# A change to a kernel

A Trainium2 kernel in Tile for eight cores. Each change is traced through the code before it is run; then its result is given, and at the end why.

## The inputs

From the reference program:

~~~python
D_MODEL = 1024
BATCH = 1
SEQ = 512
DEPTH = 1
GLA_HEADS = 4
GLA_DK = 64
GLA_DV = 128
GLA_LOWRANK = 16
GLA_TAU = 16.0
GLA_CHUNK = 64
MOBA_HEADS = 8
MOBA_DH = 64
MOBA_BLOCK = 256
MOBA_TOPK = 3
MOBA_QCHUNK = 128
REL_BUCKETS = 32
REL_MAX_DIST = 128
MEM_LEN = 256
MEM_HEADS = 4
MEM_DH = 128
N_GROUPS = 4
EXPERTS_PER_GROUP = 8
N_EXPERTS = N_GROUPS * EXPERTS_PER_GROUP
TOPK_IN_GROUP = 2
D_EXPERT = 512
MOE_BLOCK = 128
EPS = 1e-6
GLA_QK = GLA_HEADS * GLA_DK
GLA_V = GLA_HEADS * GLA_DV
MOBA_W = MOBA_HEADS * MOBA_DH
MEM_W = MEM_HEADS * MEM_DH
IN_SPLITS = (GLA_QK, GLA_QK, GLA_V, GLA_V, GLA_LOWRANK, MOBA_W, MOBA_W, MOBA_W, D_MODEL, D_MODEL)
D_IN = sum(IN_SPLITS)
SPLIT_POINTS = tuple(sum(IN_SPLITS[:i + 1]) for i in range(len(IN_SPLITS) - 1))
kernel_name = 'hybrid_gla_moba_hmoe_block'
_drawn_inputs = setup_float32
def setup_float32(seed: int = 0) -> dict:
    key = jax.random.key(0)
    ks = jax.random.split(key, 26)
    f32 = jnp.float32
    L = DEPTH
    def nrm(k, shape, scale):
        return jax.random.normal(k, shape, f32) * scale
    def gain(k, shape):
        return 1.0 + 0.02 * jax.random.normal(k, shape, f32)
    return {
        'x': nrm(ks[0], (BATCH, SEQ, D_MODEL), 1.0),
        'mem': nrm(ks[1], (BATCH, MEM_LEN, D_MODEL), 1.0),
        'g_mem': gain(ks[2], (D_MODEL,)),
        'rel_bias': nrm(ks[3], (REL_BUCKETS, MOBA_HEADS), 0.5),
        'g_mix': gain(ks[4], (L, D_MODEL)),
        'w_in': nrm(ks[5], (L, D_MODEL, D_IN), D_MODEL ** -0.5),
        'w_alpha_up': nrm(ks[6], (L, GLA_LOWRANK, GLA_QK), GLA_LOWRANK ** -0.5),
        'b_alpha': nrm(ks[7], (L, GLA_QK), 0.1),
        'g_gla_head': gain(ks[8], (L, GLA_HEADS, GLA_DV)),
        'w_proj_gla': nrm(ks[9], (L, GLA_V, D_MODEL), GLA_V ** -0.5),
        'w_proj_moba': nrm(ks[10], (L, MOBA_W, D_MODEL), MOBA_W ** -0.5),
        'w_out': nrm(ks[11], (L, D_MODEL, D_MODEL), D_MODEL ** -0.5),
        'g_cross': gain(ks[12], (L, D_MODEL)),
        'w_cq': nrm(ks[13], (L, D_MODEL, MEM_W), D_MODEL ** -0.5),
        'w_ckv': nrm(ks[14], (L, D_MODEL, 2 * MEM_W), D_MODEL ** -0.5),
        'w_co': nrm(ks[15], (L, MEM_W, D_MODEL), MEM_W ** -0.5),
        'g_moe': gain(ks[16], (L, D_MODEL)),
        'w_router_group': nrm(ks[17], (L, D_MODEL, N_GROUPS), D_MODEL ** -0.5),
        'b_router_group': nrm(ks[18], (L, N_GROUPS), 0.01),
        'w_router_expert': nrm(ks[19], (L, D_MODEL, N_EXPERTS), D_MODEL ** -0.5),
        'b_router_expert': nrm(ks[20], (L, N_EXPERTS), 0.01),
        'w_exp_gate': nrm(ks[21], (L, N_EXPERTS, D_MODEL, D_EXPERT), D_MODEL ** -0.5),
        'w_exp_up': nrm(ks[22], (L, N_EXPERTS, D_MODEL, D_EXPERT), D_MODEL ** -0.5),
        'w_exp_down': nrm(ks[23], (L, N_EXPERTS, D_EXPERT, D_MODEL), D_EXPERT ** -0.5),
        'g_final': gain(ks[24], (D_MODEL,)),
    }
def setup_float32(seed=0):
    import zlib
    import numpy as np
    out = dict(_drawn_inputs(seed))
    spreads = {}
    factors = {'g_mem': 6.391,
     'g_gla_head': 3.826,
     'g_cross': 8.0,
     'b_router_group': 22.688,
     'b_router_expert': 26.8,
     'g_final': 8.145,
     'g_moe': 8.0}
    for name, (base, spread) in spreads.items():
        noise = np.random.default_rng([zlib.crc32(name.encode()), seed]).standard_normal(out[name].shape)
        drawn = base * np.exp(spread * noise) if base else spread * noise
        out[name] = __import__('jax').numpy.asarray(drawn.astype(out[name].dtype))
    for name, factor in factors.items():
        out[name] = (out[name] * factor).astype(out[name].dtype)
    return out
def setup_inputs():
    return {k: jnp.asarray(v).astype(jnp.bfloat16) for k, v in setup_float32(0).items()}
~~~

## The kernel

This version passes the check below. Parts that the changes do not touch are left out, as marked.

~~~python
import contextlib
import math
import ml_dtypes
import numpy as np
import concourse.bass as bass
import concourse.tile as tile
from concourse import mybir
BF = mybir.dt.bfloat16
F32 = mybir.dt.float32
F32R = mybir.dt.float32r
I32 = mybir.dt.int32
U16 = mybir.dt.uint16
AF = mybir.ActivationFunctionType
ALU = mybir.AluOpType
AX = mybir.AxisListType
ds = bass.ds
EPS = 1e-6
GROUPS = [list(range(8))]
W8 = ("core_a", "core_b", "hbm")
W4 = ("core_a", "core_b")
NPRE = (2, 2)
BIG = 1e30
def input_shard_spec():
    return {
        "b_alpha": (None, W4),
        "w_alpha_up": (None, None, W4),
        "g_gla_head": (None, W4, "hbm"),
        "rel_bias": (None, W8),
        "w_ckv": (None, None, W8),
        "w_exp_gate": (None, W8, None, None),
        "w_exp_up": (None, W8, None, None),
        "w_exp_down": (None, W8, None, None),
    }
def _consts():
    c = np.zeros((128, 704), np.float32)
    k = np.arange(128)
    c[:, 0:128] = np.eye(128)
    c[:, 128:256] = (k[:, None] < k[None, :])
    same = (k[:, None] // 64) == (k[None, :] // 64)
    c[:, 256:384] = same & (k[:, None] <= k[None, :])
    c[:, 384:448] = np.arange(1, 65)[None, :]
    for b in range(4):
        c[k, 448 + 64 * b + 16 * b + k % 16] = 1.0
    return c.astype(ml_dtypes.bfloat16)
def _bucket_onehot():
    j = np.arange(640)
    d = 511 - j
    n = np.maximum(d, 0)
    nf = np.maximum(n, 1).astype(np.float32)
    large = 16 + (np.log(nf / np.float32(16)) / np.float32(math.log(8.0)) * np.float32(16)).astype(np.int32)
    large = np.minimum(large, 31)
    b = np.where(n < 16, n, large)
    e = np.zeros((33, 640), np.float32)
    ok = d >= 0
    e[b[ok], j[ok]] = 1.0
    e[32, ~ok] = 1.0
    return e.astype(ml_dtypes.bfloat16)
def kernel(tc, ins, outs, dbg=None):
    nc = tc.nc
    with contextlib.ExitStack() as ctx:
        ctx.enter_context(tc.manual_schedule(engines={mybir.EngineType.PE, mybir.EngineType.Activation, mybir.EngineType.DVE}))
        _body(ctx, tc, nc, ins, outs[0], dbg)
def _body(ctx, tc, nc, ins, out, dbg):
    V, A, G, P, S = nc.vector, nc.scalar, nc.gpsimd, nc.tensor, nc.sync
    pers = ctx.enter_context(tc.sbuf_pool(name="pers", bufs=1))
    ps = ctx.enter_context(tc.psum_pool(name="ps", bufs=8))
    def T(pool, shape, dt, name, tag=None):
        return pool.tile(shape, dt, name=name, tag=tag or name)
    def PS(shape, dt=F32, tag="b"):
        return ps.tile(shape, dt, name=tag, tag=tag, bufs=7 if tag == "b" else 1)
    def dump(name, ap):
        if dbg is not None and name in dbg:
            nc.sync.dma_start(dbg[name][:], ap)
    def after(inst, prev):
        tc.add_manual_dep(inst.ins, prev.ins.name, mybir.DependencyInfo(mybir.DependencyClass.NoSync, mybir.DependencyReason.DATA),
                          reason="activation table order")
    A.preload_act_table_set("natural_log_exp_and_others")
    pid = nc.partition_id()
    h2 = pid // 2
    cdram = nc.inline_tensor(_consts(), name="cst_in")
    edram = nc.inline_tensor(_bucket_onehot(), name="oneh_in")
    exa = ctx.enter_context(tc.sbuf_pool(name="exa", bufs=1))
    mid_cm = tc.sbuf_pool(name="mid", bufs=1, side="right")
    mid = mid_cm.__enter__()
    early_cm = tc.sbuf_pool(name="early", bufs=1)
    early = early_cm.__enter__()
    xs = T(early, [128, 4, 1024], BF, "xs", "xs")
    xd = ins["x"][0, :, :].rearrange("(i p) d -> p i d", p=128)
    for i in range(4):
        S.dma_start(xs[:, i, :], xd[:, i, :])
    gm8 = T(early, [8, 128], BF, "gm8")
    A.dma_start(gm8[:], ins["g_mix"][0, :].rearrange("(k p) -> k p", p=128))
    cb = T(pers, [128, 704], BF, "cb")
    A.dma_start(cb[:], cdram[:])
    rb = T(early, [33, 1], BF, "rb")
    V.memset(rb[32:33, :], -BIG)
    A.dma_start(rb[0:32, :], ins["rel_bias"][:])
    oneh = T(early, [33, 640], BF, "oneh")
    A.dma_start(oneh[:], edram[:])
    rows = T(early, [48, 128], BF, "rows")
    V.memset(rows[:], 0.0)
    wau_b = T(early, [80, 64], BF, "wau_b")
    G.dma_start(wau_b[64:80, :], ins["w_alpha_up"][0, :, :])
    G.dma_start(rows[40:41, 0:64], ins["b_alpha"][:])
    G.dma_start(rows[41:42, 0:64], ins["g_gla_head"][0, :, :])
    G.dma_start(rows[32:40, :], ins["g_mem"][:].rearrange("(k p) -> k p", p=128))
    for n, nm in enumerate(["g_cross", "g_moe"]):
        G.dma_start(rows[8 * n + 8:8 * n + 16, :], ins[nm][0, :].rearrange("(k p) -> k p", p=128))
    win = ins["w_in"][0, :, :].rearrange("(k p) c -> p k c", p=128)
    def wload(dst, off, n):
        S.dma_start(dst, win[:, :, ds(off, n)] if not isinstance(off, int) else win[:, :, off:off + n])
    wA = T(early, [128, 8, 128], BF, "wA")
    wB = T(early, [128, 8, 128], BF, "wB")
# ... lines 114 to 122 left out
    mems = T(early, [128, 2, 1024], BF, "mems")
    S.dma_start(mems[:], ins["mem"][0, :, :].rearrange("(i p) d -> p i d", p=128))
    wload(wV[:, :, 0:64], pid * 64 + 512, 64)
    wload(wV[:, :, 64:128], (h2 * 4 + 1 - pid) * 64 + 512, 64)
    wload(wV[:, :, 128:192], pid * 64 + 2576, 64)
    wck = T(early, [128, 8, 128], BF, "wck")
    xo = T(pers, [64, 1024], BF, "xo")
    wp = T(mid, [128, 8, 1024], BF, "wp")
    wo = T(mid, [128, 8, 1024], BF, "wo")
    wod = ins["w_out"][0, :, :].rearrange("(k p) n -> p k n", p=128)
    wcq = T(mid, [128, 8, 512], BF, "wcq")
    wco = T(mid, [128, 4, 1024], BF, "wco")
    wr = T(pers, [128, 8, 36], BF, "wr")
    brow = T(pers, [64, 36], BF, "brow")
    G.dma_start(brow[:, 0:4], ins["b_router_group"][:].to_broadcast([64, 4]))
    G.dma_start(brow[:, 4:36], ins["b_router_expert"][:].to_broadcast([64, 32]))
    gfr = T(pers, [128, 512], BF, "gfr")
    for n in range(2):
        G.dma_start(gfr[n * 64:n * 64 + 64, :], ins["g_final"][n * 512:(n + 1) * 512].unsqueeze(0).to_broadcast([64, 512]))
    wge = [T(exa, [128, 8, 512], BF, f"wge{e}") for e in range(NPRE[0])]
    wue = [T(exa, [128, 8, 512], BF, f"wue{e}") for e in range(NPRE[1])]
    wde = []
    def eload(e, which):
        t, nm = {"g": (wge, "w_exp_gate"), "u": (wue, "w_exp_up"), "d": (wde, "w_exp_down")}[which]
        S.dma_start(t[e][:], ins[nm][0, e, :, :].rearrange("(k p) n -> p k n", p=128))
    skb = T(early, [128, 640], F32, "skb", "O")
    skd = nc.dram_tensor("skew_scratch", [128, 640], F32)
    bfull = T(early, [128, 512], F32, "bfull", "bfull")
    def late_loads():
        S.dma_start(skd[:], skb[:])
        wload(wDE[:], pid * 256 + 3088, 256)
        S.dma_start(wck[:], ins["w_ckv"][0, :, :].rearrange("(k p) c -> p k c", p=128))
        S.dma_start(xo[:], ins["x"][0, ds(pid * 64, 64), :])
        S.dma_start(bfull[:], bass.AP(skd[:].tensor, 127, [[639, 128], [1, 512]]))
        for m, nm in enumerate(("w_proj_gla", "w_proj_moba")):
            for b in range(4):
                S.dma_start(wp[:, 4 * m + b, :], ins[nm][0, :, :].rearrange("(r b a) n -> b r a n", r=8, b=4)[b])
        for q in range(2):
            S.dma_start(wo[:, 4 * q:4 * q + 4, :], wod[:, 4 * q:4 * q + 4, :])
        S.dma_start(wcq[:], ins["w_cq"][0, :, :].rearrange("(k p) n -> p k n", p=128))
        S.dma_start(wco[:], ins["w_co"][0, :, :].rearrange("(k p) n -> p k n", p=128))
        S.dma_start(wr[:, :, 0:4], ins["w_router_group"][0, :, :].rearrange("(k p) n -> p k n", p=128))
        S.dma_start(wr[:, :, 4:36], ins["w_router_expert"][0, :, :].rearrange("(k p) n -> p k n", p=128))
        for e in range(2):
            if e < NPRE[0]:
                eload(e, "g")
            if e < NPRE[1]:
                eload(e, "u")
    onesb = T(pers, [128, 128], BF, "onesb")
    V.memset(onesb[:], 1.0)
    onesf = T(pers, [128, 128], F32, "onesf")
    V.memset(onesf[:], 1.0)
    onesr = T(pers, [128, 128], F32R, "onesr")
    V.tensor_copy(onesr[:], onesf[:])
    epst = T(pers, [128, 1], F32, "epst")
    V.memset(epst[:], EPS)
    idb = cb[:, 0:128]
    ub = cb[:, 128:256]
    idft = T(pers, [128, 128], F32, "idft")
    idf = idft[:]
    mskf = T(early, [128, 128], F32, "mskf")
    G.tensor_copy(mskf[:], cb[:, 256:384])
    sind = cb[:, 448:704].rearrange("p (b m) -> p b m", b=4)
    pairm = T(pers, [128, 128], F32, "pairm")
    for a in range(2):
        for b in range(2):
            G.tensor_copy(pairm[64 * a:64 * a + 64, 64 * b:64 * b + 64], cb[64 * a:64 * a + 64, 64 * a:64 * a + 64])
    wz = T(early, [128, 512], BF, "wz", "ssb")
    V.memset(wz[:], 0.0)
    def warm(n, wsrc=cb):
        pw = PS([128, 512])
        for i in range(n):
            P.matmul(pw[:], onesb[:], wsrc[:, 0:512], start=True, stop=True)
    def rstd_of(dst, src, n):
        parts = dst.shape[0]
        A.activation(dst, src, AF.Ln, bias=epst[0:parts, :], scale=1.0 / n)
        return A.activation(dst, dst, AF.Exp, scale=-0.5)
    warm(6, wz)
    vec = T(pers, [128, 48], F32, "vec")
    ss = T(early, [128, 6], F32, "ss")
    rs = T(early, [128, 6], F32, "rs")
    junk = T(early, [128, 1024], BF, "junk")
    junk2 = T(early, [128, 1024], BF, "junk2", "ks")
    def sumsq_a(col, src):
        A.activation(junk[:], src, AF.Square, accum_out=ss[:, col:col + 1])
    pv = PS([128, 8], BF)
    P.transpose(pv[:], gm8[:], idb[0:8, 0:8])
    sumsq_a(0, xs[:, 0, :])
    A.copy(vec[:, 0:8], pv[:])
    V.scalar_tensor_tensor(junk2[:], xs[:, 1, :], 1.0, xs[:, 1, :], op0=ALU.mult, op1=ALU.mult, accum_out=ss[:, 1:2])
    sumsq_a(2, xs[:, 2, :])
    V.tensor_copy(idft[:], idb)
    rbb = T(early, [33, 128], BF, "rbb")
    V.tensor_copy(rbb[:], rb[:].to_broadcast([33, 128]))
    xh = T(early, [128, 8, 512], BF, "xh")
    xl = T(early, [128, 8, 512], BF, "xl")
    pts = [PS([128, 2, 512], BF) for _ in range(4)]
    for i in range(4):
        for k in range(8):
            P.transpose(pts[k // 2][:, k % 2, i * 128:(i + 1) * 128], xs[:, i, k * 128:(k + 1) * 128], idb)
    pbk = [PS([128, 320]) for _ in range(2)]
    for n in range(2):
        P.matmul(pbk[n][:], rbb[:], oneh[:, n * 320:(n + 1) * 320], start=True, stop=True)
    KO = (0, 2, 4, 6, 1, 3, 5, 7)
    for k in KO:
        pt = pts[k // 2][:, k % 2, :]
        A.activation(xh[:, k, :], pt, AF.Copy, scale=vec[:, k:k + 1])
        V.scalar_tensor_tensor(xl[:, k, :], pt, vec[:, k:k + 1], xh[:, k, :], op0=ALU.mult, op1=ALU.subtract)
        if k == 4:
            A.copy(skb[:, 0:320], pbk[0][:])
            V.tensor_copy(skb[:, 320:640], pbk[1][:])
    late_loads()
    sumsq_a(3, xs[:, 3, :])
    rstd_of(rs[:, 0:4], ss[:, 0:4], 1024)
    def mmk(pp, w, m, k, n):
        P.matmul(pp[0:m, :], w[:, k, :], (xh, xl)[n][:, k, :], start=(k == 0 and n == 0), stop=(k == 7 and n == 1))
    pC = PS([128, 512], tag="q")
    pA = PS([128, 512])
# ... lines 241 to 243 left out
    def go(n, pp, w, m, seq):
        for _ in range(n):
            if seq:
                k, t = seq.pop(0)
                P.matmul(pp[0:m, :], w[:, k, :], (xh, xl)[t][:, k, :], start=(k == 0 and t == 0), stop=(k == 7 and t == 1))
    for j in range(9):
        go(2, pC, wC, 80, seqC)
        if j > 0:
            go(2, pA, wA, 128, seqA)
        if j == 6:
            prb = PS([128, 512])
            for i in range(4):
                P.matmul(prb[:, i * 128:(i + 1) * 128], rs[:, i:i + 1].to_broadcast([128, 128]), idf, start=True, stop=True)
            A.copy(rbc[:], prb[:])
            pv = PS([128, 48], BF)
# ... lines 259 to 278 left out
    A.activation(lab[:], pal[:], AF.Abs, bias=ba)
    A.activation(lab[:], lab[:], AF.Exp, scale=-1.0)
    A.activation(lab[:], lab[:], AF.Ln, bias=1.0)
    sr = T(early, [64, 512], F32, "sr")
    A.activation(sr[:], ra[0:64, :], AF.Exp, scale=-1.0)
    A.activation(sr[:], sr[:], AF.Ln, bias=1.0)
    A.activation(sr[:], sr[:], AF.Exp, scale=-1.0)
    G.tensor_tensor(sr[:], sr[:], ra[0:64, :], op=ALU.mult)
    la = T(early, [64, 512], F32, "la")
# ... lines 288 to 298 left out
    def vproj(i):
        pvv = PS([128, 192])
        for k in range(8):
            for n, xx in enumerate((xh, xl)):
                P.matmul(pvv[:], xx[:, k, i * 128:(i + 1) * 128], wV[:, k, :], start=(k == 0 and n == 0),
                         stop=(k == 7 and n == 1))
        A.activation(vg[:, i, :], pvv[:, 0:128], AF.Copy, scale=rs[:, i:i + 1])
        A.activation(vm[:, i, 0:64], pvv[:, 128:192], AF.Copy, scale=rs[:, i:i + 1])
    PT = T(early, [128, 4, 512], F32, "PT", "xs")
    ssb_ = T(early, [128, 4, 512], F32, "ssb", "ssb")
    ssb = [ssb_[:, i, :] for i in range(4)]
    nmx = T(early, [128, 4], F32, "nmx")
    def score(i):
        n = (i + 1) * 128
        pss = PS([128, 512])
        P.matmul(pss[:, 0:n], qs[64:128, i * 128:(i + 1) * 128], ks[64:128, 0:n], start=True, stop=True)
        V.tensor_tensor(ssb[i][:, 0:n], pss[:, 0:n], bfull[:, 512 - n:512], op=ALU.add)
        V.tensor_reduce(nmx[:, i:i + 1], ssb[i][:, 0:n], axis=AX.X, op=ALU.max, negate=True)
        A.activation(ssb[i][:, 0:n], ssb[i][:, 0:n], AF.Exp, bias=nmx[:, i:i + 1])
    def ptrans(i):
        ppt = PS([128, 4, 128])
        for j in range(i + 1):
            P.transpose(ppt[:, j, :], ssb[i][:, j * 128:(j + 1) * 128], idf)
        dst = PT[:, 0:i + 1, i * 128:(i + 1) * 128]
        if i % 2 == 0:
            A.copy(dst, ppt[:, 0:i + 1, :])
        else:
            V.tensor_copy(dst, ppt[:, 0:i + 1, :])
    t1 = T(early, [64, 8, 64], F32, "t1")
# ... lines 328 to 333 left out
    vproj(0)
    V.tensor_tensor(t1[:], bb[:], bb[:, :, 31:32].to_broadcast([64, 8, 64]), op=ALU.subtract)
    score(3)
    A.activation(e1[:], fl(t1), AF.Exp, scale=1.0 / 16)
    A.activation(e2[:], fl(t1), AF.Exp, scale=-1.0 / 16)
    V.tensor_tensor(t2[:], bb[:], bb[:, :, 63:64].to_broadcast([64, 8, 64]), op=ALU.subtract)
    vproj(1)
    V.tensor_tensor(e1[:], e1[:], qs[0:64, :], op=ALU.mult)
    V.tensor_tensor(e2[:], e2[:], ks[0:64, :], op=ALU.mult)
    A.activation(e4[:], fl(t2), AF.Exp, scale=-1.0 / 16)
    score(2)
    G.tensor_tensor(e4[:], e4[:], ks[0:64, :], op=ALU.mult)
    A.activation(fl(e3), fl(bb), AF.Exp, scale=1.0 / 16)
# ... lines 347 to 379 left out
    def gate(n, ks_):
        if n not in pzs:
            pzs[n] = PS([128, 512])
        for k in ks_:
            for m in range(2):
                P.matmul(pzs[n][:], wDE[:, k, n * 128:(n + 1) * 128], (xh, xl)[m][:, k, :], start=(k == 0 and m == 0),
                         stop=(k == 7 and m == 1))
    def gate_mul(n):
        zv = zsend[:, :, n, :]
        V.tensor_tensor(zv, pzs[n][:].rearrange("p (s c) -> p s c", s=8), rbc[:].rearrange("p (s c) -> p s c", s=8), op=ALU.mult)
        A.activation(zv, zv, AF.Exp, scale=-1.0)
    def gate_fin(n):
        zv = zsend[:, :, n, :]
        A.activation(zv, zv, AF.Ln, bias=1.0)
        A.activation(zv, zv, AF.Exp, scale=-1.0)
# ... lines 395 to 440 left out
    HQ = [(slice(q * 256, q * 256 + 256), slice(q * 4, q * 4 + 4)) for q in range(2)]
    gate_mul(1)
    for c, _ in HQ:
        A.activation(rcm[:, c], pom[64:128, c], AF.Ln)
    for c, _ in HQ:
# ... lines 446 to 452 left out
    def xchg(dst, src, **kw):
        with tc.collective(replica_groups=GROUPS, shared_outs=[dst], sems=1) as cc:
            (r,) = cc.sems
            inc = cc.remote_dma_broadcast_einops(dst, src, remote_sem=r, **kw)
            cc.wait_inc(r, inc, acquire=[dst])
    fsac = lambda t: t.rearrange("p s a c -> p s (a c)")
    with tc.collective(replica_groups=GROUPS, shared_outs=[orecv[:], zrecv[:]], sems=2) as cc:
        cc.remote_dma_broadcast_einops(fsac(orecv[:]), fsac(osend[:]), remote_sem=cc.sems[0], rearrange="R (b a) S c -> S (R a) b c", sizes={"a": 16})
        cc.remote_dma_broadcast_einops(fsac(zrecv[:]), fsac(zsend[:]), remote_sem=cc.sems[1], rearrange="R p S c -> S p R c")
        for i, dst in enumerate((orecv[:], fsac(zrecv[:]))):
            cc.wait_inc(cc.sems[i], 16, acquire=[dst])
    pmb = PS([128, 256])
    for i in range(2):
# ... lines 466 to 488 left out
    early_cm.__exit__(None, None, None)
    late = ctx.enter_context(tc.sbuf_pool(name="late", bufs=1, reuse_waits="tile"))
    wge += [T(late, [128, 8, 512], BF, f"wge{e}") for e in range(NPRE[0], 4)]
    wue += [T(late, [128, 8, 512], BF, f"wue{e}") for e in range(NPRE[1], 4)]
    wde += [T(late, [128, 4, 1024], BF, f"wde{e}") for e in range(4)]
    def hold(tiles, src):
        for t in tiles:
            G.tensor_copy(t[0:1, 0, 0:1], src)
# ... lines 497 to 499 left out
    for w, e in early_w:
        eload(e, w)
    def L(shape, dt, name):
        return T(late, shape, dt, name)
    HF = (slice(0, 4), slice(4, 8))
    def splith(dst, src, sl):
        A.copy(dst[0][:, sl, :], src)
        V.tensor_tensor(dst[1][:, sl, :], src, dst[0][:, sl, :], op=ALU.subtract)
    def tokmm(dst, w, cts, ks_, src, first, last):
        for j, ct in enumerate(cts):
            for k in ks_:
                for n in range(2):
                    P.matmul(dst[:, j, :], w[:, k, ct * 128:(ct + 1) * 128], src[n][:, k, :], start=(first and ct == cts[0] and k == ks_[0] and n == 0),
                             stop=(last and k == ks_[-1] and n == 1), skip_group_check=True)
    def gbc(n):
        return vec[:, 8 * n:8 * n + 8].unsqueeze(2).to_broadcast([128, 8, 64])
# ... lines 516 to 524 left out
    for h in HF:
        pg = PS([128, 4, 64])
        pm = PS([128, 4, 64])
        for j in range(4):
# ... lines 529 to 533 left out
            for c in range(4):
                for n in range(2):
                    f, l = (c == 0 and n == 0), (c == 3 and n == 1)
                    P.matmul(pm[:, j, :], wp[:, 4 + c, cs], orecv[:, c, 2 + n, :], start=f, stop=l)
        V.tensor_tensor(mg[:, h, :], pg[:], zall[:, h, :], op=ALU.mult)
# ... lines 539 to 541 left out
    for h in range(2):
        tokmm(px[h], wo, range(4 * h, 4 * h + 4), range(0, 4), mgs, False, False)
    x1 = L([128, 8, 64], F32, "x1")
    x1g = L([128, 8, 64], F32, "x1g")
    x1s = (L([128, 8, 64], BF, "x1h"), L([128, 8, 64], BF, "x1l"))
    sq1 = L([128, 8, 64], F32R, "sq1")
    for a, h in enumerate(HF):
        tokmm(px[a], wo, range(h.start, h.stop), range(4, 8), mgs, False, True)
        V.tensor_tensor(x1g[:, h, :], px[a][:], gbc(1)[:, h, :], op=ALU.mult)
        splith(x1s, x1g[:, h, :], h)
        A.activation(sq1[:, h, :], px[a][:], AF.Square)
        A.copy(x1[:, h, :], px[a][:])
    dump("x1", x1[:])
    pq = PS([128, 4, 64])
    pn = PS([128, 4, 64])
    tokmm(pq, wcq, range(4), range(0, 4), x1s, True, False)
    for a, h in enumerate(HF):
        P.matmul(pn[:].rearrange("p k t -> p (k t)"), onesr[:], sq1[:, h, :].rearrange("p k t -> p (k t)"), start=(a == 0), stop=(a == 1))
    tokmm(pq, wcq, range(4), range(4, 8), x1s, False, True)
    r1 = L([128, 64], F32, "r1")
    V.tensor_reduce(r1[:], pn[:].rearrange("p k t -> p t k"), axis=AX.X, op=ALU.add)
    rstd_of(r1[:], r1[:], 1024)
    px2 = [PS([128, 4, 64]) for _ in HF]
    def resid(a):
        P.matmul(px2[a][:].rearrange("p k t -> p (k t)"), idf, x1[:, HF[a], :].rearrange("p k t -> p (k t)"), start=True, stop=False,
                 skip_group_check=True)
    resid(0)
    qm = L([128, 4, 64], F32, "qm")
    V.scalar_tensor_tensor(qm[:], pq[:], 128.0 ** -0.5, r1[:].unsqueeze(1).to_broadcast([128, 4, 64]), op0=ALU.mult, op1=ALU.mult)
    mn = L([128, 2], F32, "mn")
    sm = L([128, 2], F32, "sm")
# ... lines 573 to 577 left out
    for a in range(2):
        for o in range(2):
            P.matmul(psc[a][o * 64:o * 64 + 64, :], qm[:, 2 * a + o, :], kvr[:, 2 * a + o, :], start=True, stop=True, skip_group_check=True)
        V.tensor_reduce(mn[:, a:a + 1], psc[a][:], axis=AX.X, op=ALU.max, negate=True)
        A.activation(pe[:, a, :], psc[a][:], AF.Exp, bias=mn[:, a:a + 1], accum_out=sm[:, a:a + 1])
    resid(1)
    for a in range(2):
        V.reciprocal(sm[:, a:a + 1], sm[:, a:a + 1])
        V.tensor_scalar(pe[:, a, :], pe[:, a, :], sm[:, a:a + 1], None, op0=ALU.mult)
        for m in range(2):
            P.transpose(ptp[a][:, m, :], pe[:, a, m * 128:(m + 1) * 128], idf)
        A.copy(pts_[0][:, 2 * a:2 * a + 2, :], ptp[a][:])
    for a in range(2):
        c = slice(2 * a, 2 * a + 2)
        V.tensor_tensor(pts_[1][:, c, :], ptp[a][:], pts_[0][:, c, :], op=ALU.subtract)
    for a in range(2):
        pov = PS([128, 2, 64])
        for o in range(2):
            vv = kvr[:, 4 + 2 * a + o, :].bitcast(BF)
            for n, (vo, po_) in enumerate(((0, 0), (256, 0), (0, 1))):
                for m in range(2):
                    P.matmul(pov[:, o, :], vv[:, vo + m * 128:vo + (m + 1) * 128], pts_[po_][:, 2 * a + m, o * 64:o * 64 + 64],
                             start=(m == 0 and n == 0), stop=(m == 1 and n == 2))
        splith(ovs, pov[:], slice(2 * a, 2 * a + 2))
    x2 = T(pers, [128, 8, 64], F32, "x2")
    x2g = L([128, 8, 64], F32, "x2g")
    x2s = (L([128, 8, 64], BF, "x2h"), L([128, 8, 64], BF, "x2l"))
# ... lines 605 to 608 left out
    for a in range(2):
        tokmm(px2[a], wco, range(4 * a, 4 * a + 4), range(0, 2), ovs, False, False)
    for a, h in enumerate(HF):
        tokmm(px2[a], wco, range(h.start, h.stop), range(2, 4), ovs, False, True)
        V.tensor_tensor(x2g[:, h, :], px2[a][:], gbc(2)[:, h, :], op=ALU.mult)
        A.copy(x2s[0][:, h, :], x2g[:, h, :])
        A.activation(sq2[:, h, :], px2[a][:], AF.Square)
    for h in HF:
        V.tensor_tensor(x2s[1][:, h, :], x2g[:, h, :], x2s[0][:, h, :], op=ALU.subtract)
    for h in HF:
        for k in range(h.start, h.stop):
            P.matmul(pr[:], x2s[0][:, k, :], wr[:, k, :], start=(k == 0), stop=False)
        for k in range(h.start, h.stop):
            P.matmul(pn2[:], sq2[:, k, :], onesr[:, 0:2], start=(k == 0), stop=(k == 7))
# ... lines 623 to 625 left out
    for k in range(8):
        P.matmul(pr[:], x2s[1][:, k, :], wr[:, k, :], start=False, stop=(k == 7))
    for k in range(4, 8):
        P.transpose(pht[:, k, :], x2s[0][:, k, :], idb)
    r2 = L([64, 1], F32, "r2")
    rstd_of(r2[:], pn2[:, 0:1], 1024)
    hsend = L([64, 1024], BF, "hsend")
    wsend = L([64, 32], BF, "wsend")
    lg = L([64, 36], F32, "lg")
    V.scalar_tensor_tensor(lg[:], pr[:], r2[:], brow[:], op0=ALU.mult, op1=ALU.add)
    def hput(n):
        A.activation(hsend[:, n * 512:(n + 1) * 512], pht[:].rearrange("p k c -> p (k c)")[:, n * 512:(n + 1) * 512], AF.Copy, scale=r2[:])
    hput(0)
    dump("lg", lg[:])
# ... lines 640 to 642 left out
    sg4 = L([64, 2], F32, "sg4")
    pen = L([64, 4], F32, "pen")
    V.tensor_scalar(pen[:], lg[:, 0:4], ngm[:], 0.0, op0=ALU.add, op1=ALU.is_lt)
    el = L([64, 4, 8], F32, "el")
    V.scalar_tensor_tensor(el[:], pen[:].unsqueeze(2).to_broadcast([64, 4, 8]), -BIG, lg[:, 4:36].rearrange("p (g e) -> p g e", g=4),
                           op0=ALU.mult, op1=ALU.add)
    elf = el[:].rearrange("p g e -> p (g e)")
    top = L([64, 8], F32, "top")
    V.max(top[:], elf)
    nv1 = L([64, 1], F32, "nv1")
    V.tensor_scalar(nv1[:], top[:, 0:1], -1.0, None, op0=ALU.mult)
    A.activation(ge4[:], lg[:, 0:4], AF.Exp, bias=ngm[:], accum_out=sg4[:, 0:1])
    ee = L([64, 32], F32, "ee")
    last_exp = A.activation(ee[:], elf, AF.Exp, bias=nv1[:])
    hput(1)
    after(A.preload_act_table_set("silu_and_others"), last_exp)
    wsel = L([64, 32], F32, "wsel")
    V.scalar_tensor_tensor(wsel[:], elf, top[:, 1:2], ee[:], op0=ALU.is_ge, op1=ALU.mult, accum_out=sg4[:, 1:2])
    V.reciprocal(sg4[:], sg4[:])
    V.tensor_scalar(wsend[:], wsel[:], sg4[:, 0:1], sg4[:, 1:2], op0=ALU.mult, op1=ALU.mult)
    for a, h in enumerate(HF):
        A.copy(x2[:, h, :], px2[a][:])
    dump("x2", x2[:])
    mid_cm.__exit__(None, None, None)
    moe = ctx.enter_context(tc.sbuf_pool(name="moe", bufs=1, side="right", reuse_waits="tile"))
    def M(shape, dt, name, tag=None):
        return T(moe, shape, dt, name, tag)
    hallh = M([128, 4, 1024], BF, "hallh", "hallh")
    hallw = M([128, 4, 32], BF, "hallw")
    with tc.collective(replica_groups=GROUPS, shared_outs=[hallh[:], hallw[:]], sems=3) as cc:
        for i, (dst, src) in ((0, (hallh[:, :, 0:512], hsend[:, 0:512])), (2, (hallw[:], wsend[:])),
                              (1, (hallh[:, :, 512:1024], hsend[:, 512:1024]))):
            cc.remote_dma_broadcast_einops(dst, src, remote_sem=cc.sems[i], repeat="R (b a) c -> S (R a) b c", sizes={"a": 16})
        for i, dst in ((2, hallw[:]), (0, hallh[:, :, 0:512]), (1, hallh[:, :, 512:1024])):
            cc.wait_inc(cc.sems[i], 16, acquire=[dst])
    warm(12)
    hold(wde, hallh[0:1, 0, 0:1])
    for e in range(4):
        eload(e, "d")
    mka = M([128, 4, 32], BF, "mka")
    V.tensor_scalar(mka[:], hallw[:], 0.0, None, op0=ALU.is_gt)
    mk = M([128, 4, 4], BF, "mk")
    V.tensor_copy(mk[:], mka[:, :, ds(pid * 4, 4)])
    wl = M([128, 4, 4], F32, "wl")
    V.tensor_copy(wl[:], hallw[:, :, ds(pid * 4, 4)])
    pp = PS([128, 4, 4])
    for b in range(4):
        for c in range(b + 1):
            P.matmul(pp[:, b, :], ub if c == b else onesb[:, 0:128], mk[:, c, :], start=(c == 0), stop=(c == b))
    posm = M([128, 4, 4], F32, "posm")
    posb = M([128, 4, 4], BF, "posb")
# ... lines 694 to 696 left out
    for b in range(4):
        P.matmul(pct[:], onesb[:, 0:1], mka[:, b, :], start=(b == 0), stop=(b == 3))
    warm(2)
    cmax = M([1, 1], F32, "cmax")
    cint = M([1, 1], I32, "cint")
# ... lines 702 to 707 left out
    pout = M([128, 4, 1024], BF, "pout")
    yrecv = M([128, 4, 1024], BF, "yrecv")
    def moe_slots():
        pxg = [PS([128, 2, 256]) for _ in range(4)]
        for b in range(4):
            V.tensor_tensor(sel[:, b], cb[:, 384:448].unsqueeze(1).to_broadcast([128, 4, 64]),
                            posb[:, b, :].unsqueeze(2).to_broadcast([128, 4, 64]), op=ALU.is_equal)
            G.tensor_tensor(selw[:, b], sel[:, b], wl[:, b, :].unsqueeze(2).to_broadcast([128, 4, 64]), op=ALU.mult)
            for k in range(8):
                P.matmul(pxg[k // 2][:, k % 2, :], hallh[:, b, k * 128:(k + 1) * 128], sel[:, b].rearrange("p e c -> p (e c)"),
                         start=(b == 0 and k % 2 == 0), stop=(b == 3), skip_group_check=True)
        for kp in range(4):
            if kp % 2 == 0:
                A.copy(xg[:, 2 * kp:2 * kp + 2, :], pxg[kp][:])
            else:
                V.tensor_copy(xg[:, 2 * kp:2 * kp + 2, :], pxg[kp][:])
        def up(e, kb):
            pgu = PS([128, 8, 64])
            for k0 in range(0, 8, kb):
                for ct in range(8):
                    w = (wge if ct < 4 else wue)[e]
                    for k in range(k0, k0 + kb):
                        P.matmul(pgu[:, ct, :], w[:, k, (ct % 4) * 128:(ct % 4 + 1) * 128], xg[:, k, e * 64:(e + 1) * 64],
                                 start=(k == 0 and ct == 0), stop=(k == 7), skip_group_check=True)
            sg = M([128, 4, 64], F32, f"sgl{e}", f"sgl{e % 2}")
            last = A.activation(sg[:], pgu[:, 0:4, :], AF.Silu)
            V.tensor_tensor(hid[e][:], sg[:], pgu[:, 4:8, :], op=ALU.mult)
            return last
        def down(pr_):
            for n in range(2):
                py = PS([128, 512])
                for f in range(4):
                    for e in (2 * pr_, 2 * pr_ + 1):
                        o = (e % 2) * 64
                        P.matmul(py[o:o + 64, :], hid[e][:, f, :], wde[e][:, f, n * 512:(n + 1) * 512], start=(f == 0),
                                 stop=(f == 3), skip_group_check=True)
                if n == 0:
                    A.copy(yy[pr_][:, n * 512:(n + 1) * 512], py[:])
                else:
                    V.tensor_copy(yy[pr_][:, n * 512:(n + 1) * 512], py[:])
        up(0, 2)
        pst = PS([128, 2, 4, 128], BF)
        for q in range(2):
            for b in range(4):
                P.transpose(pst[:, q, b, :], selw[:, b, 2 * q:2 * q + 2, :].rearrange("p e c -> p (e c)"), idb)
        V.tensor_copy(swt[:], pst[:])
        up(1, 8)
        up(2, 8)
        last = up(3, 8)
        down(0)
        down(1)
        return last
    def comb_mm(pc, b, n, q):
        P.matmul(pc[:], swt[:, q, b, :], yy[q][:, n * 512:(n + 1) * 512], start=(q == 0), stop=(q == 1))
    def combine(b, evac, pcs=None):
        if pcs is None:
            pcs = [PS([128, 512]) for _ in range(2)]
            for n in range(2):
                comb_mm(pcs[n], b, n, 0)
        for n in range(2):
            comb_mm(pcs[n], b, n, 1)
            evac(pout[:, b, n * 512:(n + 1) * 512], pcs[n][:], n)
    def ycopy(dst, src, n):
        A.copy(dst, src) if n == 0 else V.tensor_copy(dst, src)
    pf = PS([128, 512], tag="q")
    def give_back(compute, last):
        with tc.collective(replica_groups=GROUPS, shared_outs=[yrecv[:]], sems=4) as cc:
            pcs = {}
            for b in range(2 if compute else 0):
                pcs[b] = [PS([128, 512]) for _ in range(2)]
                for n in range(2):
                    comb_mm(pcs[b][n], b, n, 0)
            for b in range(4):
                if compute:
                    combine(b, ycopy, pcs.get(b))
                cc.remote_dma_broadcast_einops(yrecv[:, b, :], pout[:, b, :], remote_sem=cc.sems[b],
                                               rearrange="R (S a) c -> S (R a) c", sizes={"a": 16})
            if compute:
                for k in range(8):
                    o, c = (k // 4) * 64, (k % 4) * 128
                    P.matmul(pf[o:o + 64, c:c + 128], x2[:, k, :], idf, start=(k % 4 == 0), stop=False, skip_group_check=True)
            for b in range(4):
                cc.wait_inc(cc.sems[b], 16, acquire=[yrecv[:, b, :]])
                for n in range(2):
                    P.matmul(pf[n * 64:n * 64 + 64, :], sind[:, b, :], yrecv[:, b, n * 512:(n + 1) * 512], start=False,
                             stop=(b == 3 and last), skip_group_check=True)
    last_silu = moe_slots()
    V.tensor_reduce(cmax[:], pct[:], axis=AX.X, op=ALU.max)
    V.tensor_copy(cint[:], cmax[:])
    give_back(True, True)
    cv = nc.values_load(cint[:], min_val=0, max_val=512)
    after(A.preload_act_table_set("natural_log_exp_and_others"), last_silu)
    sq3 = M([128, 512], F32, "sq3")
    s3 = M([128, 1], F32, "s3")
    x3g = M([128, 512], F32, "x3g")
    r3 = M([128, 1], F32, "r3")
    def final_stats():
        pn3 = PS([128, 1])
        A.activation(sq3[:], pf[:], AF.Square, accum_out=s3[:])
        V.tensor_tensor(x3g[:], pf[:], gfr[:], op=ALU.mult)
        P.matmul(pn3[:], pairm[:], s3[:], start=True, stop=True)
        rstd_of(r3[:], pn3[:], 1024)
    with tc.If(cv > 64, preferred_fallthrough_block=False) as cond:
        V.memset(pout[:], 0.0)
        with tc.For_i(0, (cv - 1) // 64):
            V.tensor_scalar(posm[:], posm[:], -64.0, None, op0=ALU.add)
            V.tensor_copy(posb[:], posm[:])
            moe_slots()
            for b in range(4):
                combine(b, lambda dst, src, n: V.tensor_tensor(dst, src, dst, op=ALU.add))
        give_back(False, True)
        A.preload_act_table_set("natural_log_exp_and_others")
        final_stats()
    with cond.Else():
        final_stats()
    fsend = M([128, 512], BF, "fsend")
    A.activation(fsend[:, 0:256], x3g[:, 0:256], AF.Copy, scale=r3[:])
    V.tensor_scalar(fsend[:, 256:512], x3g[:, 256:512], r3[:], None, op0=ALU.mult)
    fall = M([128, 2, 8, 256], BF, "fall", "hallh")
    od = out[0].rearrange("(r p) (f n c) -> p f n r c", p=64, f=2, n=2)
    with tc.collective(replica_groups=GROUPS, shared_outs=[fall[:]], sems=2) as cc:
        for n in range(2):
            cc.remote_dma_broadcast_einops(fall[:, n], fsend[:, n * 256:(n + 1) * 256], remote_sem=cc.sems[n], repeat="R p c -> S p R c")
        for n in range(2):
            cc.wait_inc(cc.sems[n], 16, acquire=[fall[:, n]])
            for f in range(2):
                (S if f == 0 else A).dma_start(od[:, f, n], fall[f * 64:f * 64 + 64, n])
~~~

## The check

Each version is built for the chip and then run in the instruction-level simulator with its race detector on. The run must end, and the outputs must be finite and agree with the reference within bounds. A version can fail by a data race, a semaphore race, a deadlock, NaN or inf, wrong values, a read of memory that it has not written, or a refusal by the build. The simulator fills memory that was never written with NaN and refuses most reads of bytes that still belong to an earlier tile. Tile gives a tile its slot at its first write; tiles of one tag take their slots in the order in which the code first writes them, while other ready work may be reordered; a deadlock over slots is found when the kernel is built.

## Change 1, to the kernel above

~~~diff
--- before.py
+++ after.py
@@ -32,7 +32,7 @@
         "w_exp_down": (None, W8, None, None),
     }
 def _consts():
-    c = np.zeros((128, 704), np.float32)
+    c = np.zeros((128, 832), np.float32)
     k = np.arange(128)
     c[:, 0:128] = np.eye(128)
     c[:, 128:256] = (k[:, None] < k[None, :])
@@ -41,6 +41,7 @@
     c[:, 384:448] = np.arange(1, 65)[None, :]
     for b in range(4):
         c[k, 448 + 64 * b + 16 * b + k % 16] = 1.0
+    c[:, 704:832] = (k[:, None] % 32) == (k[None, :] % 32)
     return c.astype(ml_dtypes.bfloat16)
 def _bucket_onehot():
     j = np.arange(640)
@@ -67,7 +68,7 @@
     def T(pool, shape, dt, name, tag=None):
         return pool.tile(shape, dt, name=name, tag=tag or name)
     def PS(shape, dt=F32, tag="b"):
-        return ps.tile(shape, dt, name=tag, tag=tag, bufs=7 if tag == "b" else 1)
+        return ps.tile(shape, dt, name=tag, tag=tag, bufs=6 if tag == "b" else 2)
     def dump(name, ap):
         if dbg is not None and name in dbg:
             nc.sync.dma_start(dbg[name][:], ap)
@@ -90,7 +91,7 @@
         S.dma_start(xs[:, i, :], xd[:, i, :])
     gm8 = T(early, [8, 128], BF, "gm8")
     A.dma_start(gm8[:], ins["g_mix"][0, :].rearrange("(k p) -> k p", p=128))
-    cb = T(pers, [128, 704], BF, "cb")
+    cb = T(pers, [128, 832], BF, "cb")
     A.dma_start(cb[:], cdram[:])
     rb = T(early, [33, 1], BF, "rb")
     V.memset(rb[32:33, :], -BIG)
@@ -136,9 +137,8 @@
     brow = T(pers, [64, 36], BF, "brow")
     G.dma_start(brow[:, 0:4], ins["b_router_group"][:].to_broadcast([64, 4]))
     G.dma_start(brow[:, 4:36], ins["b_router_expert"][:].to_broadcast([64, 32]))
-    gfr = T(pers, [128, 512], BF, "gfr")
-    for n in range(2):
-        G.dma_start(gfr[n * 64:n * 64 + 64, :], ins["g_final"][n * 512:(n + 1) * 512].unsqueeze(0).to_broadcast([64, 512]))
+    gfr = T(pers, [128, 256], BF, "gfr")
+    G.dma_start(gfr[:], bass.AP(ins["g_final"][:].tensor, 0, [[256, 4], [0, 32], [1, 256]]))
     wge = [T(exa, [128, 8, 512], BF, f"wge{e}") for e in range(NPRE[0])]
     wue = [T(exa, [128, 8, 512], BF, f"wue{e}") for e in range(NPRE[1])]
     wde = []
@@ -183,10 +183,8 @@
     mskf = T(early, [128, 128], F32, "mskf")
     G.tensor_copy(mskf[:], cb[:, 256:384])
     sind = cb[:, 448:704].rearrange("p (b m) -> p b m", b=4)
-    pairm = T(pers, [128, 128], F32, "pairm")
-    for a in range(2):
-        for b in range(2):
-            G.tensor_copy(pairm[64 * a:64 * a + 64, 64 * b:64 * b + 64], cb[64 * a:64 * a + 64, 64 * a:64 * a + 64])
+    quadm = T(pers, [128, 128], F32, "quadm")
+    G.tensor_copy(quadm[:], cb[:, 704:832])
     wz = T(early, [128, 512], BF, "wz", "ssb")
     V.memset(wz[:], 0.0)
     def warm(n, wsrc=cb):
@@ -220,7 +218,7 @@
     for i in range(4):
         for k in range(8):
             P.transpose(pts[k // 2][:, k % 2, i * 128:(i + 1) * 128], xs[:, i, k * 128:(k + 1) * 128], idb)
-    pbk = [PS([128, 320]) for _ in range(2)]
+    pbk = [PS([128, 320], tag="q") for _ in range(2)]
     for n in range(2):
         P.matmul(pbk[n][:], rbb[:], oneh[:, n * 320:(n + 1) * 320], start=True, stop=True)
     KO = (0, 2, 4, 6, 1, 3, 5, 7)
@@ -655,7 +653,6 @@
     ee = L([64, 32], F32, "ee")
     last_exp = A.activation(ee[:], elf, AF.Exp, bias=nv1[:])
     hput(1)
-    after(A.preload_act_table_set("silu_and_others"), last_exp)
     wsel = L([64, 32], F32, "wsel")
     V.scalar_tensor_tensor(wsel[:], elf, top[:, 1:2], ee[:], op0=ALU.is_ge, op1=ALU.mult, accum_out=sg4[:, 1:2])
     V.reciprocal(sg4[:], sg4[:])
@@ -663,6 +660,7 @@
     for a, h in enumerate(HF):
         A.copy(x2[:, h, :], px2[a][:])
     dump("x2", x2[:])
+    after(A.preload_act_table_set("silu_and_others"), last_exp)
     mid_cm.__exit__(None, None, None)
     moe = ctx.enter_context(tc.sbuf_pool(name="moe", bufs=1, side="right", reuse_waits="tile"))
     def M(shape, dt, name, tag=None):
@@ -675,7 +673,13 @@
             cc.remote_dma_broadcast_einops(dst, src, remote_sem=cc.sems[i], repeat="R (b a) c -> S (R a) b c", sizes={"a": 16})
         for i, dst in ((2, hallw[:]), (0, hallh[:, :, 0:512]), (1, hallh[:, :, 512:1024])):
             cc.wait_inc(cc.sems[i], 16, acquire=[dst])
-    warm(12)
+    warm(6)
+    pf = [PS([128, 256], tag="q") for _ in range(2)]
+    for h in range(2):
+        for k in range(8):
+            o, c = (k // 2) * 32, (k % 2) * 128
+            P.matmul(pf[h][o:o + 32, c:c + 128], x2[:, k, 32 * h:32 * h + 32], idf, start=(k % 2 == 0), stop=False, skip_group_check=True,
+                     tile_position=(0, o))
     hold(wde, hallh[0:1, 0, 0:1])
     for e in range(4):
         eload(e, "d")
@@ -769,8 +773,7 @@
             evac(pout[:, b, n * 512:(n + 1) * 512], pcs[n][:], n)
     def ycopy(dst, src, n):
         A.copy(dst, src) if n == 0 else V.tensor_copy(dst, src)
-    pf = PS([128, 512], tag="q")
-    def give_back(compute, last):
+    def give_back(compute):
         with tc.collective(replica_groups=GROUPS, shared_outs=[yrecv[:]], sems=4) as cc:
             pcs = {}
             for b in range(2 if compute else 0):
@@ -782,32 +785,41 @@
                     combine(b, ycopy, pcs.get(b))
                 cc.remote_dma_broadcast_einops(yrecv[:, b, :], pout[:, b, :], remote_sem=cc.sems[b],
                                                rearrange="R (S a) c -> S (R a) c", sizes={"a": 16})
-            if compute:
-                for k in range(8):
-                    o, c = (k // 4) * 64, (k % 4) * 128
-                    P.matmul(pf[o:o + 64, c:c + 128], x2[:, k, :], idf, start=(k % 4 == 0), stop=False, skip_group_check=True)
             for b in range(4):
                 cc.wait_inc(cc.sems[b], 16, acquire=[yrecv[:, b, :]])
-                for n in range(2):
-                    P.matmul(pf[n * 64:n * 64 + 64, :], sind[:, b, :], yrecv[:, b, n * 512:(n + 1) * 512], start=False,
-                             stop=(b == 3 and last), skip_group_check=True)
+    fall = M([128, 2, 8, 256], BF, "fall")
+    od = out[0].rearrange("(r f t) (q c) -> f q t r c", r=8, f=2, q=4)
+    fsend = M([128, 2, 256], BF, "fsend")
+    sq3 = M([128, 2, 256], F32, "sq3")
+    x3g = M([128, 2, 256], F32, "x3g")
+    s3 = M([128, 2], F32, "s3")
+    r3 = M([128, 2], F32, "r3")
+    def finish():
+        with tc.collective(replica_groups=GROUPS, shared_outs=[fall[:]], sems=2) as cc:
+            for h in range(2):
+                for b in (2 * h, 2 * h + 1):
+                    for q in range(4):
+                        P.matmul(pf[h][32 * q:32 * q + 32, :], sind[:, b, 32 * h:32 * h + 32], yrecv[:, b, q * 256:(q + 1) * 256],
+                                 start=False, stop=(b % 2 == 1), skip_group_check=True, tile_position=(0, 32 * q))
+                A.activation(sq3[:, h, :], pf[h][:], AF.Square, accum_out=s3[:, h:h + 1])
+                V.tensor_tensor(x3g[:, h, :], pf[h][:], gfr[:], op=ALU.mult)
+                pn3 = PS([128, 1])
+                P.matmul(pn3[:], quadm[:], s3[:, h:h + 1], start=True, stop=True)
+                rstd_of(r3[:, h:h + 1], pn3[:], 1024)
+                V.tensor_scalar(fsend[:, h, :], x3g[:, h, :], r3[:, h:h + 1], None, op0=ALU.mult)
+                cc.remote_dma_broadcast_einops(fall[:, h], fsend[:, h, :], remote_sem=cc.sems[h], repeat="R p c -> S p R c")
+            for h in range(2):
+                cc.wait_inc(cc.sems[h], 16, acquire=[fall[:, h]])
+                for q in range(4):
+                    (S if q % 2 == 0 else A).dma_start(od[h, q], fall[32 * q:32 * q + 32, h])
     last_silu = moe_slots()
     V.tensor_reduce(cmax[:], pct[:], axis=AX.X, op=ALU.max)
     V.tensor_copy(cint[:], cmax[:])
-    give_back(True, True)
+    give_back(True)
+    after(A.preload_act_table_set("natural_log_exp_and_others"), last_silu)
+    finish()
     cv = nc.values_load(cint[:], min_val=0, max_val=512)
-    after(A.preload_act_table_set("natural_log_exp_and_others"), last_silu)
-    sq3 = M([128, 512], F32, "sq3")
-    s3 = M([128, 1], F32, "s3")
-    x3g = M([128, 512], F32, "x3g")
-    r3 = M([128, 1], F32, "r3")
-    def final_stats():
-        pn3 = PS([128, 1])
-        A.activation(sq3[:], pf[:], AF.Square, accum_out=s3[:])
-        V.tensor_tensor(x3g[:], pf[:], gfr[:], op=ALU.mult)
-        P.matmul(pn3[:], pairm[:], s3[:], start=True, stop=True)
-        rstd_of(r3[:], pn3[:], 1024)
-    with tc.If(cv > 64, preferred_fallthrough_block=False) as cond:
+    with tc.If(cv > 64, preferred_fallthrough_block=False):
         V.memset(pout[:], 0.0)
         with tc.For_i(0, (cv - 1) // 64):
             V.tensor_scalar(posm[:], posm[:], -64.0, None, op0=ALU.add)
@@ -815,20 +827,6 @@
             moe_slots()
             for b in range(4):
                 combine(b, lambda dst, src, n: V.tensor_tensor(dst, src, dst, op=ALU.add))
-        give_back(False, True)
+        give_back(False)
         A.preload_act_table_set("natural_log_exp_and_others")
-        final_stats()
-    with cond.Else():
-        final_stats()
-    fsend = M([128, 512], BF, "fsend")
-    A.activation(fsend[:, 0:256], x3g[:, 0:256], AF.Copy, scale=r3[:])
-    V.tensor_scalar(fsend[:, 256:512], x3g[:, 256:512], r3[:], None, op0=ALU.mult)
-    fall = M([128, 2, 8, 256], BF, "fall", "hallh")
-    od = out[0].rearrange("(r p) (f n c) -> p f n r c", p=64, f=2, n=2)
-    with tc.collective(replica_groups=GROUPS, shared_outs=[fall[:]], sems=2) as cc:
-        for n in range(2):
-            cc.remote_dma_broadcast_einops(fall[:, n], fsend[:, n * 256:(n + 1) * 256], remote_sem=cc.sems[n], repeat="R p c -> S p R c")
-        for n in range(2):
-            cc.wait_inc(cc.sems[n], 16, acquire=[fall[:, n]])
-            for f in range(2):
-                (S if f == 0 else A).dma_start(od[:, f, n], fall[f * 64:f * 64 + 64, n])
+        finish()
~~~

### Trace

**Step 1. The diff in order.**
- `_consts`: 704 to 832 columns, adding a `k%32 == m%32` mask. `cb` widens to match.
- `PS`: tag "b" goes from 7 to 6 buffers, other tags from 1 to 2. Total stays 8.
- `gfr`: [128,512] to [128,256], one DMA with a hand-built pattern.
- `pairm` is replaced by `quadm`, copied from `cb[:, 704:832]`.
- `pbk` moves to tag "q".
- The silu preload moves behind the `x2` copies.
- `warm(12)` becomes `warm(6)`. `pf` becomes two "q" tiles, filled from `x2` right after the hall exchange.
- `give_back` loses its `pf` matmuls. `finish()` holds the `yrecv` matmuls, statistics, scaling, broadcast and output DMAs.
- `fall` gets its own tag; `od`, `fsend`, `sq3`, `x3g`, `s3` and `r3` change shape.
- `finish()` runs once before the `If` and again inside it; `Else` goes.

**Step 2. Is the gfr DMA legal and right?** The source `[[256, 4], [0, 32], [1, 256]]` has 4*32*256 = 32768 elements, and the destination 128*256 = 32768. Dimension counts differ (3 against 2). The passing `wp[:, 4 * m + b, :]` load also puts a [8,16,1024] source into a [128,1024] destination, so the builder takes that form. Partition 32q+t receives g[256q .. 256q+255]. The zero step is on the source, which may repeat. The last element read is 3*256+255 = 1023, in bounds.

**Step 3. PSUM slots in the early part.** Wanted "b" tiles are `pw`, `pv` and four `pts`: six. `pbk[0]` and `pbk[1]` take the two "q" slots. `pC` is the third "q" tile and needs the slot of `pbk[0]` or `pbk[1]`. The reader `A.copy(skb[:, 0:320], pbk[0][:])` stands at k == 4, before `late_loads()` and before the first `pC` matmul. The PE instructions ahead of it need nothing from `pC`, so no cycle forms.

**Step 4. Do six "b" slots suffice later?** Output projection: `px` 2 plus `pg`/`pm` for two halves makes 6. Then `px` 2, `pq`, `pn`, `px2` 2: again 6. `psc` needs a slot back: `px` is released by the `A.copy(x1...)` reads, and `pn` by the reduction to `r1`, all ahead of the score matmuls. `px2` 2, `psc` 2 and `ptp` 2 make 6, and `pov` can follow once `pe` has consumed `psc`. Router: `px2` 2, `pr`, `pn2`, `pht` make 5. The middle attention region (`pzs`, `pom`, `pal`) is largely left out; its peak cannot be formed from the printed lines.

**Step 5. Slots in the expert part.** `pct` is live until `V.tensor_reduce(cmax[:], pct[:]...)`, after `moe_slots()`. Held: `pct` 1, `pxg` 4, leaving one. `up(0, 2)` takes it once `pp` is read; `pst` then takes a `pxg` slot, whose evacuations stand earlier in the code. In `give_back(True)` the reduce has freed `pct`; `pcs` takes 4 and `combine(2)` takes 2, total 6. `combine(3)` reuses slots freed by `combine(0)`'s copies, which stand before it. The slots turn over.

**Step 6. The pf seed.** For k = 0: o = 0, c = 0, start True. k = 1: o = 0, c = 128, start False; its columns' bits were cleared by k = 0, so it overwrites. k = 5: o = 64, c = 128. k = 7: o = 96, c = 128. Each start clears only the quadrant it writes: the Trainium skill's PSUM page gives the zero region as bank times written quadrants. M is 32, so ⌈M/32⌉ is one quadrant. Thus k = 6 does not clear quadrants 0 to 2. `tile_position=(0, o)` equals the operand's row start 0 and the output's start partition o, the match the TensorE page demands. Is `x2` written before? `A.copy(x2[:, h, :], px2[a][:])` precedes the exchange for both halves.

**Step 7. The expert sum.** Block b carries own tokens 16b..16b+15, and `sind` is nonzero in column 16b + k%16. For h = 0, b = 0 uses columns 0-15 and b = 1 columns 16-31 of the slice 0:32. For h = 1, b = 2 gives 32-47 and b = 3 gives 48-63, inside 32:64. The omitted blocks would add zero to that half. q = 3 reads yrecv columns 768:1024 and writes partitions 96:128. The seed has feature k*128 = 256*(k//2) + 128*(k%2), the same layout. All have K = 128, so no two row tiles meet in one bank.

**Step 8. Statistics.** `quadm[k,m]` is 1 where k%32 == m%32, so each output partition sums the four quadrants of one token; the divisor 1024 fits 4*256. `s3[:, h:h+1]` is written by the accumulating Square before it is read. ScalarE and VectorE both read `pf[h]`, a pair the skill says collides in one bank; Tile serializes two engines on one bank of a tensor. While they read `pf[0]`, PE may write `pf[1]`, another bank.

**Step 9. Activation tables.** The preload for Ln and Exp stands before `finish()` and after `last_silu`; manual order keeps ScalarE in code order. The moved silu preload now follows only copies and still precedes the first Silu.

**Step 10. yrecv between two collectives.** Each `yrecv[:, b, :]` is acquired by `cc.wait_inc(cc.sems[b], 16, acquire=[yrecv[:, b, :]])`, then read outside that block. `hallh` is used in exactly this form. Can a peer's second-round write overtake the reads? A second `give_back(False)` declares `shared_outs=[yrecv[:]]`, whose readiness depends on the earlier `yrecv` readers as tile accesses. The Trainium skill does not say how the collective raises it; the declaration carries that dependence.

**Step 11. Output twice.** `od[h, q]` is [32,8,256] and `fall[32 * q:32 * q + 32, h]` is [32,8,256]; row r*64 + 32h + t, column 256q + c. If cv exceeds 64, the second `finish()` overwrites `out`. Its DMAs read `fall` after fresh remote writes, and those must follow the first DMAs' reads of `fall`; a DMA's semaphore completes only when data has landed, so first stores precede second ones. `pf` then holds x2 plus pass one, with bits set, and start False adds the later contribution. `cv` derives from all 32 experts on every core, so branches agree.

**Step 12. Space.** `fall` adds 2*8*256*2 = 8192 bytes per partition in `moe`. `cb` adds 256 and `gfr` saves 512. Printed late-phase tiles come to about 32 KiB `exa`, 64 KiB late weights, some 40 KiB `moe` and perhaps 25 KiB small tiles. That is below 208 KiB by a margin, though unseen tiles keep the total open.

**Step 13. Weighing.** No printed line yields a fault. The riskiest new access is the seed of `pf` in 32-partition column tiles, followed by accumulation in a later collective; `start=(k % 2 == 0)` per quadrant and the matching `tile_position` close it. The remaining doubt is six "b" slots in the unprinted attention region, and the collective's handling of a repeated `finish()`. The forecast is a pass.

Verdict before the run: it passes the check (chance of passing: 75 in 100).

### Result

The version passed the check.

## Why change 1 passed

A near version deadlocked:

~~~text
concourse.bass_interp.DeadlockException: Deadlock detected!
Tile fall_1448 (needed by I-1869, InstRemoteDMABroadcastHostgenTriggerAnt from kernel.py::798) is waiting for a slot of tag 'hallh' of pool 'moe' (bufs=1); all of that tag's slots are held by hallh_1362.
If the tiles on a line above must be live at the same time, raise bufs= for their tag or give some of them another tag.
Core 0, ins I-1886, InstRemoteDMABroadcastHostgenTriggerAnt from kernel.py::810 deadlocked waiting for instruction I-1869, InstRemoteDMABroadcastHostgenTriggerAnt from kernel.py::798 to complete in instruction I-1886
[cut]
~~~

From that version to this one:

~~~diff
--- before.py
+++ after.py
@@ -788,5 +788,5 @@
             for b in range(4):
                 cc.wait_inc(cc.sems[b], 16, acquire=[yrecv[:, b, :]])
-    fall = M([128, 2, 8, 256], BF, "fall", "hallh")
+    fall = M([128, 2, 8, 256], BF, "fall")
     od = out[0].rearrange("(r f t) (q c) -> f q t r c", r=8, f=2, q=4)
     fsend = M([128, 2, 256], BF, "fsend")
~~~

The pass could most easily have broken at the lifetime of `hallh`. The change calls `finish()` before the `If`, so `fall` is first written there. After it, in code order, the loop's `moe_slots()` still reads `hallh[:, b, k * 128:(k + 1) * 128]` as a matmul operand. The two tiles must therefore be live together. `fall = M([128, 2, 8, 256], BF, "fall")` gives `fall` a slot of its own.

The near version kept tag `"hallh"` in a pool with `bufs=1`. Its message names both tiles: `fall_1448` waits, and `hallh_1362` holds the only slot. Counting from the printed hunk, kernel.py::798 is `finish()`'s `with tc.collective(...)` and kernel.py::810 is its broadcast of `fsend`; I-1886 waits for I-1869. The message does not name what keeps `hallh_1362` held; the code does, since the loop's `moe_slots()` has the only printed reads of `hallh` after the first `finish()`.

The deciding rule comes from the message: tiles that must be live at the same time need more `bufs=` or different tags. The kernel before the change shared the tag safely, because its `fall` was first written after the whole `If`/`Else`, behind every `moe_slots()`. Only the build or simulator verdict is shown; behaviour on a chip was not run.

The trace in hindsight. The forecast was right, but no step met the decisive point. Step 1 recorded that "`fall` gets its own tag", and step 12 treated this only as "8192 bytes per partition" of space; the bytes recount correctly. Neither asked whether `hallh` is still read after the first `finish()`. Step 13 ranked the `pf` seed as riskiest instead. 

Step 4's attention region rested on left-out lines, and step 12's total was an estimate. Step 10 took the collective's readiness from the `shared_outs` declaration. The pass settles, for the checker, that six "b" slots build, that the space fits and that the repeated `finish()` is accepted. Whether the test's inputs took the arm with cv above 64 is not shown.

To carry over. When a change moves a tile's first write ahead of a conditional loop, check whether the old tile of the same tag is still read inside that loop; if the two must then be live at the same time, `bufs=1` is too few and they need more `bufs=` or different tags.
